# A change to a kernel

A Trainium2 kernel in raw Bass. Each change is traced through the code before it is run; then its result is given, and at the end why.

## The inputs

From the reference program:

~~~python
D_MODEL = 1024
BATCH = 1
SEQ = 256
DEPTH = 2
GMLP_GROUPS = 8
GMLP_GROUP_DIM = 64
GMLP_WIDTH = GMLP_GROUPS * GMLP_GROUP_DIM
CHUNK = 128
MLA_HEADS = 8
QK_NOPE_DIM = 64
QK_ROPE_DIM = 32
V_HEAD_DIM = 64
Q_LORA_RANK = 384
KV_LORA_RANK = 256
QK_HEAD_DIM = QK_NOPE_DIM + QK_ROPE_DIM
MLA_WIDTH = MLA_HEADS * V_HEAD_DIM
ROPE_THETA = 10000.0
Q_BLOCK = 128
IN_SPLITS = (
    GMLP_WIDTH,
    2 * GMLP_WIDTH,
    2 * GMLP_WIDTH + Q_LORA_RANK,
    2 * GMLP_WIDTH + Q_LORA_RANK + KV_LORA_RANK,
    2 * GMLP_WIDTH + Q_LORA_RANK + KV_LORA_RANK + QK_ROPE_DIM,
    2 * GMLP_WIDTH + Q_LORA_RANK + KV_LORA_RANK + QK_ROPE_DIM + D_MODEL,
)
IN_TOTAL = 2 * GMLP_WIDTH + Q_LORA_RANK + KV_LORA_RANK + QK_ROPE_DIM + 2 * D_MODEL
DENSE_FF = 2752
N_EXPERTS = 8
TOP_K = 2
EXPERT_FF = 3584
MOE_BLOCK = 128
N_DENSE = (DEPTH + 1) // 2
N_MOE = DEPTH // 2
EPS = 1e-6
kernel_name = "hybrid_gmlp_mla_moe_block"
_drawn_inputs = setup_inputs
def setup_inputs(seed: int = 0) -> dict:
    key = jax.random.key(seed)
    ks = iter(jax.random.split(key, 32))
    L, D = DEPTH, D_MODEL
    def nrm(shape, scale):
        return jax.random.normal(next(ks), shape, jnp.float32) * scale
    return {
        "x": nrm((BATCH, SEQ, D), 1.0),
        "c": nrm((BATCH, D), 1.0),
        "positions": jnp.broadcast_to(jnp.arange(SEQ, dtype=jnp.int32)[None, :], (BATCH, SEQ)),
        "ada_w": nrm((L, D, 6 * D), D ** -0.5),
        "ada_b": nrm((L, 6 * D), 0.02),
        "norm_mix_pre": 1.0 + nrm((L, D), 0.05),
        "norm_mix_post": 1.0 + nrm((L, D), 0.05),
        "norm_ffn_pre": 1.0 + nrm((L, D), 0.05),
        "norm_ffn_post": 1.0 + nrm((L, D), 0.05),
        "w_in": nrm((L, D, IN_TOTAL), D ** -0.5),
        "gmlp_ln_g": 1.0 + nrm((L, GMLP_WIDTH), 0.05),
        "gmlp_ln_b": nrm((L, GMLP_WIDTH), 0.02),
        "gmlp_ws": nrm((L, GMLP_GROUPS, CHUNK, CHUNK), CHUNK ** -0.5),
        "gmlp_bs": 1.0 + nrm((L, GMLP_GROUPS, CHUNK), 0.02),
        "mla_q_norm": 1.0 + nrm((L, Q_LORA_RANK), 0.05),
        "mla_w_uq": nrm((L, Q_LORA_RANK, MLA_HEADS * QK_HEAD_DIM), Q_LORA_RANK ** -0.5),
        "mla_kv_norm": 1.0 + nrm((L, KV_LORA_RANK), 0.05),
        "mla_w_ukv": nrm((L, KV_LORA_RANK, MLA_HEADS * (QK_NOPE_DIM + V_HEAD_DIM)), KV_LORA_RANK ** -0.5),
        "w_branch_a": nrm((L, GMLP_WIDTH, D), GMLP_WIDTH ** -0.5),
        "w_branch_b": nrm((L, MLA_WIDTH, D), MLA_WIDTH ** -0.5),
        "w_out": nrm((L, D, D), D ** -0.5),
        "ffn_w_gate": nrm((N_DENSE, D, DENSE_FF), D ** -0.5),
        "ffn_w_up": nrm((N_DENSE, D, DENSE_FF), D ** -0.5),
        "ffn_w_down": nrm((N_DENSE, DENSE_FF, D), DENSE_FF ** -0.5),
        "moe_router": nrm((N_MOE, D, N_EXPERTS), D ** -0.5),
        "moe_router_bias": nrm((N_MOE, N_EXPERTS), 0.01),
        "moe_w1": nrm((N_MOE, N_EXPERTS, D, EXPERT_FF), D ** -0.5),
        "moe_w3": nrm((N_MOE, N_EXPERTS, D, EXPERT_FF), D ** -0.5),
        "moe_w2": nrm((N_MOE, N_EXPERTS, EXPERT_FF, D), EXPERT_FF ** -0.5),
    }
def setup_inputs(seed=0):
    import zlib
    import numpy as np
    out = dict(_drawn_inputs(seed))
    spreads = {}
    factors = {'mla_q_norm': 5.888, 'gmlp_ln_b': 2.67}
    for name, (base, spread) in spreads.items():
        noise = np.random.default_rng([zlib.crc32(name.encode()), seed]).standard_normal(out[name].shape)
        drawn = base * np.exp(spread * noise) if base else spread * noise
        out[name] = __import__('jax').numpy.asarray(drawn.astype(out[name].dtype))
    for name, factor in factors.items():
        out[name] = (out[name] * factor).astype(out[name].dtype)
    return out
~~~

## The kernel

This version passes the check below. Parts that the changes do not touch are left out, as marked.

~~~python
import itertools
from contextlib import ExitStack
import numpy as np
import concourse.bass as bass
from concourse import mybir
P = 128
D = 1024
SEQ = 256
T = SEQ // P
K = D // P
L = 2
GROUPS, GDIM = 8, 64
# ... lines 13 to 23 left out
FF_TILES = [(g, c) for g, w in enumerate(FF_SIZES) for c in range((w + P - 1) // P)]
# ... lines 25 to 31 left out
GRP = 512
NG = FF_EXP // GRP
SPARE = 4
ITEMS = EXPERTS + SPARE
CH = 2048
# ... lines 37 to 70 left out
UNIT_AT = {u: i for i, u in enumerate(UNIT_ORDER)}
def mixer_chunks(l):
# ... lines 73 to 83 left out
    for name in GATE_ORDER:
        out.append((name, "w_" + name[:2], (l, int(name[2])), CH))
    out += [(f"wo{j}", "w_o", (l, j), CH) for j in range(4)]
    return [((f"m{l}." + n), t, i, e) for n, t, i, e in out]
def ffn_chunks():
    out = []
    for j, w in enumerate(FF_SIZES):
        at = FF_SIZES[:j].count(w)
        for kind in ("fg", "fu"):
# ... lines 93 to 97 left out
CHUNK = {name: s for s, (name, _, _, _) in enumerate(WEIGHTS)}
# ... lines 99 to 106 left out
def stream():
    out = [("first", 0, k) for k in range(K)]
    for s in range(PLAIN, NW):
        for a, (_, _, at) in enumerate(ADA_AT):
            if s in at:
                out.append(("ada", a, at.index(s)))
        out.append(("w", s, 0))
    return out
STREAM = stream()
RAW_OF = {(kind, n, q): r for r, (kind, n, q) in enumerate(STREAM)}
# ... lines 117 to 123 left out
def raw_ring():
    out, free, fills, last = [], [(0, slot) for slot in FIRST_PLACES], [0] * PLACES, [None] * PLACES
    turn = {slot: k for k, slot in enumerate(FIRST_PLACES)}
# ... lines 127 to 129 left out
    def take(r, slot, full):
        free.append((r + (1 if r < NR and STREAM[r][0] != "w" else HELD), slot))
        out.append((slot, full, fills[full], last[slot]))
        last[slot] = r
    for r in range(NR + ITEMS * PER_ITEM):
# ... lines 135 to 137 left out
        for z in range(2 if in_pair(r) else 1):
            if c + z in JOINS:
                free.append((-1, JOINS[c + z]))
# ... lines 141 to 154 left out
LAST_IN = [max(r for r, (s, *_) in enumerate(RING) if s == slot) for slot in range(PLACES)]
GATES = [(l, v) for l, v in ADA if v in (G_M, G_F)]
def spot(kind, g, half=1):
    if kind == "w2":
        c = 6 * (g + 1) + 4 + half
    else:
        c = 6 * g + (0 if kind == "w1" else 2) + half
    return c if c < 4 else c - 2
def item_order():
    out = []
    for g in range(NG):
        out += [(spot(kind, g, h), kind, g, h) for kind in ("w1", "w3") for h in range(2)]
        if g:
            out += [(spot("w2", g - 1, h), "w2", g - 1, h) for h in range(2)]
    return out
LAST = [(PER_ITEM - 2 + h, "w2", NG - 1, h) for h in range(2)]
# ... lines 171 to 174 left out
UNITS_ALL = EXPERTS * NG
SMALL_ITEMS = (0,) + tuple(range(LARGE, EXPERTS))
# ... lines 177 to 179 left out
def units():
    out, at = [], [0, 0]
    for n in range(UNITS_ALL):
        small = n in SMALL_AT
        item, g = divmod(at[small], NG)
        out.append(((SMALL_ITEMS if small else LARGE_ITEMS)[item], g))
        at[small] += 1
    return out
UNITS = units()
FIRST = {i: UNITS.index((i, 0)) for i in range(EXPERTS)}
FINAL = {i: UNITS.index((i, NG - 1)) for i in range(EXPERTS)}
END = EXPERTS - 1
SMALL = [i in SMALL_ITEMS for i, _ in UNITS]
N_LARGE = [SMALL[:n].count(False) for n in range(UNITS_ALL + 1)]
N_SMALL = [SMALL[:n].count(True) for n in range(UNITS_ALL + 1)]
PREPS = (0, 1, 5, 2, 6, 3, 7, 4)
PREP_OF = {i: p for p, i in enumerate(PREPS)}
PREP_AT = {i: (n, n + 1, n + 2, n + 3) for i, n in {1: 2, 5: 5, 2: 10, 6: 18, 3: 23, 7: 30, 4: 35}.items()}
SELECT_AT, ROWS_AT = ({at[z]: i for i, at in PREP_AT.items()} for z in range(2))
TURN_AT = {at[2 + h]: (i, h) for i, at in PREP_AT.items() for h in range(2)}
FINISH = sorted((i for i in range(EXPERTS) if i != END), key=FINAL.get)
FINISHED = {i: f + 1 for f, i in enumerate(FINISH)}
FINISH_AT = {FINAL[i] + 2: i for i in FINISH}
CLEAR_AT = PREP_AT[END][1] + 1
ROWS_OUT = {}
for _n in range(UNITS_ALL):
    if _n in FINISH_AT:
        ROWS_OUT[FINISH_AT[_n]] = 16 * (len(ROWS_OUT) + 1)
    if _n == CLEAR_AT:
        ROWS_OUT[END] = 16 * (len(ROWS_OUT) + 1)
ALL_ROWS = max(ROWS_OUT.values())
def same_kind_before(order, i):
# ... lines 212 to 221 stand in the diff
SPLIT_CHUNKS = [c for c in range(ITEMS * PER_ITEM) if c not in PLAIN_CHUNKS]
SPLIT_NO = {c: z for z, c in enumerate(SPLIT_CHUNKS)}
Y_BANK = (3, 5)
X_FIRST = (4, 7, 4, 7)
X_BANK = (1, 3)
CQ_BANK, KR_BANK, V_BANK, U_BANK = (0, 5), (1, 6), (2, 3), (4, 7)
FG_BANK, FU_BANK = (0, 1), (2, 7)
R_BANK = (0, 5)
GATHER_BANK = (7, 6, 1, 2)
QT_BANK, KT_BANK = (1, 2, 3, 4), (5, 6, 0, 1)
S_BANK = {0: 2, 2: 3, 3: 4, 1: 5, 4: 0, 5: 1}
PT_BANK = {0: 2, 2: 3, 3: 4, 1: 5, 4: 4, 5: 5}
BR_BANK = (0, 1, 2, 4)
GATE_BANK = {("a", 0): (6, 7), ("b", 0): (3, 7), ("a", 1): (6, 4), ("b", 1): (3, 7)}
MERGED_BANK = ((4, 6), (0, 7))
AB_BANK = ((5, 0), (1, 2))
def build(nc, A, out):
    with ExitStack() as ctx:
        def sb(name, shape, dt=f32):
            return ctx.enter_context(nc.sbuf_tensor(name, shape, dt))
        def sem(name):
            return ctx.enter_context(nc.semaphore(name))
        def place():
            return -(-nc.sbuf_base // 32) * 32
# ... lines 246 to 252 left out
        r3 = sb("r3", [P, T * D])
# ... lines 254 to 259 left out
        gate_m = sb("gate_m", [P, D])
# ... lines 261 to 272 left out
        before = sb("before", [P, P])
# ... lines 274 to 302 left out
        ps = ctx.enter_context(nc.psum_tensor("ps", [P, 8, 512], f32))
# ... lines 304 to 312 left out
        k_tok = r4[:, 0:T * HEADS * QKD].rearrange("p (t h d) -> p t h d", t=T, h=HEADS)
        pT = r3[:, 0:4 * 512].rearrange("p (u s) -> p u s", u=4)
        lat = r4[:, 0:T * LATC * P].rearrange("p (t d) -> p t d", t=T)
        S = r4[:, :].rearrange("p (u s) -> p u s", u=4)
        v_tok = r5[:, :].rearrange("p (t d) -> p t d", t=T)
        qT = r6[0:QKD, 0:HEADS * SEQ].rearrange("p (h s) -> p h s", h=HEADS)
        kT = r6[0:QKD, HEADS * SEQ:2 * HEADS * SEQ].rearrange("p (h s) -> p h s", h=HEADS)
        ln_g, ln_b = r6[:, HEADS * SEQ:HEADS * SEQ + GW], r6[:, HEADS * SEQ + GW:HEADS * SEQ + 2 * GW]
        merged = r6[:, HEADS * SEQ:2 * HEADS * SEQ].rearrange("p (t d) -> p t d", t=T)
        y_exp = r6[:, 0:T * D].rearrange("p (t d) -> p t d", t=T)
        xn = r6[:, T * D:2 * T * D].rearrange("p (t d) -> p t d", t=T)
        o_sb = xn
        x_rows = cbc
        ws = r7[:, :].rearrange("p (g t) -> p g t", g=GROUPS)
        gate_f = r7
        c_row = r7[0:1, :]
        x_scaled = r7[:, :].rearrange("p (t d) -> p t d", t=T)
        early = [r4[:, 320:320 + 2 * (QR + KVR + ROPE)], r3[:, 0:2 * GW], r6[:, 0:1344], r3[:, 1024:1024 + 2 * GW],
                 r6[:, 1344:2688], r5[:, 0:2 * GW], r6[:, 2688:4032], gate_m[:, 0:2 * GW]]
        diag = r4[:, 4 * 512 - T * P:].rearrange("p (t s) -> p t s", t=T)
        slots_i, eidx_i = r4[:, 0:P].bitcast(i32), r4[:, P:P + EXPERTS].bitcast(i32)
        tok_i = r4[:, P + EXPERTS:P + EXPERTS + T].bitcast(i32)
        ang = r4[:, 2 * P:2 * P + T * HALF].rearrange("p (t d) -> p t d", t=T)
        hs = [(r2 if g == NG - 1 else r3)[:, at:at + GRP] for g in range(NG)
              for at in [0 if g == NG - 1 else 1024 + GRP * (g % 2)]]
        h_large = r3[:, 1024:1024 + GRP]
        h_small = r3[:, 1024:1024 + GRP // 2]
        slots_s = r4[:, 768:768 + P]
        y_second = (cbc, gate_m)
        x_staged = r3[:, 0:K * P].rearrange("p (k s) -> p k s", k=K)
        y_rows = {False: r5[:, :], True: gate_m[:, 0:GRP]}
        no_rows = r3[:, 1536:1536 + GRP]
        half_rows_y = rows_y.rearrange("r (q d) -> (r q) d", q=2)
        E = EXPERTS
        def routing_tiles():
            at = [0]
            def tile(*shape):
                n = int(np.prod(shape))
                v = r4[:, 1024 + at[0]:1024 + at[0] + n]
                at[0] += n
                return v.rearrange("p (a b) -> p a b", a=shape[0]) if len(shape) == 2 else (
                    v.rearrange("p (a b c) -> p a b c", a=shape[0], b=shape[1]) if len(shape) == 3 else v)
            ex, sel, lg, rank = tile(T, E), tile(T, E), tile(T, E), tile(T, E)
            wra, wrb = tile(K, E), tile(K, E)
            at[0] += K * E
            bw, base = tile(E), tile(E)
            cmp, eq = tile(T, E, E), tile(T, E, E)
            second, ov, orank, ee, one, w3 = tile(1), tile(E), tile(E), tile(E, E), tile(SPARE, E), tile(T, SPARE, E)
            which = ee[:, 0:SPARE, :]
            info_f = tile(ITEMS + 1)
            slot_x, gate_x, over = tile(T, E), tile(T, E), tile(T, E)
            cnt, order, capx, perm = tile(E), tile(E), tile(E), tile(E, E)
            which_choice, choice_tab = tile(T, E, E), tile(T, E)
            return (ex, sel, lg, rank, wra, wrb, bw, base, cmp, eq, second, ov, orank, ee, one, w3, which, info_f, slot_x, gate_x,
# ... lines 367 to 372 left out
        def hT_small(n):
            return b_whole[0][:, 6:8, 0:P] if n == UNITS_ALL - 1 else b_whole[0][:, 4:6, 0:P]
# ... lines 375 to 429 left out
        used = sem("used")
# ... lines 431 to 455 left out
        m_gt, m_gtc, m_silu, m_hb, m_t, m_hh, m_h = (sem(n) for n in ("m_gt", "m_gtc", "m_silu", "m_hb", "m_t", "m_hh", "m_h"))
# ... lines 457 to 463 left out
        m_sm = sem("m_sm")
# ... lines 465 to 471 left out
        def _(sp):
# ... lines 473 to 499 left out
            for r, (kind, n, q) in enumerate(STREAM):
# ... lines 501 to 508 left out
                if kind == "first":
                    src, e = A["w_first"][q], CH
                elif kind == "ada":
                    l, v = ADA[n]
                    src, e = A["w_ada"][l, v, q], CH
                else:
                    _, t, (a, b), e = WEIGHTS[n]
                    src = A[t][a, b]
                sp.dma_start(raw_of(r, e), src).then_inc(raw_full[RING[r][0]], 16)
                if kind == "first":
                    early_load(q)
            def moe_load(r, kind, e, g, half):
                paired = in_pair(r)
                if paired and half:
                    return
                at = slice(0, 2 * CH) if paired else slice(half * CH, (half + 1) * CH)
                slot_free(r)
                if paired:
                    slot_free(r + 1)
                src = A["moe_" + kind]
                src = src[e, g, :, at] if isinstance(e, int) else \
                    src[bass.ds(e, 1), g, :, at].rearrange("e p n -> p (e n)")
                sp.dma_start(pair_of(r) if paired else raw_of(r), src).then_inc(raw_full[RING[r][1]], 16)
            expert = {0: 0}
            def unit_loads(n, kinds):
                for kind in kinds:
                    i, g = UNITS[n]
                    for half in range(2):
                        moe_load(NR + unit_chunk(n, kind, half), kind, expert[i], g, half)
# ... lines 538 to 551 stand in the diff
                    at = slice(half * 512, (half + 1) * 512)
                    sp.dma_start(out[0, t * P:(t + 1) * P, at], o_sb[:, t, at]).then_inc(out_done, 16)
            sp.wait_ge(route_ready, 1)
            spare = sp.value_load(info[0:1, ITEMS:ITEMS + 1], min_val=0, max_val=SPARE)
            store(0)
            with sp.If(spare > 0):
                for i in range(EXPERTS, ITEMS):
                    with sp.If(spare > i - EXPERTS):
                        item_loads(i, sp.value_load(info[0:1, i:i + 1], min_val=0, max_val=EXPERTS - 1))
                store(1)
                sp.wait_ge(out_done, 128)
            sp.wait_ge(out_done, 64)
        @block.gpsimd
        def _(pool):
            def load_ws(l):
                pool.dma_start(r7[:, :], A["ws"][l]).then_inc(ws_in, 16)
            def load_ln(l):
                pool.dma_start(ln_g, A["ln_g"][l:l + 1].to_broadcast([P, GW])).then_inc(ln_in, 16)
                pool.dma_start(ln_b, A["ln_b"][l:l + 1].to_broadcast([P, GW])).then_inc(ln_in, 16)
            def spread_gate(g, dst, s):
                pool.wait_ge(gv_ready, g + 1)
                pool.dma_start(gate_rows[g], gv[:, g, :]).then_inc(gate_out, 16)
                pool.wait_ge(gate_out, 16 * (g + 1))
                pool.dma_start(dst[:, :], gate_rows[g:g + 1].rearrange("o p k -> o (p k)").to_broadcast([P, D])).then_inc(s, 16)
            def mask_ws(l):
# ... lines 577 to 627 left out
            for dst, quarter in ((cosT, 0.25), (sinT, 0.0)):
# ... lines 629 to 632 left out
                for c, src in ((C1, ang[:, :, :]), (C2, r), (C3, r)):
                    link(pool.tensor_scalar(turn, dst[:, :, :], -c, None, ALU.mult))
                    link(pool.tensor_tensor(r, src, turn, ALU.add))
# ... lines 636 to 644 left out
            spread_gate(0, gate_m, gate_m_in)
# ... lines 646 to 648 left out
            spread_gate(2, gate_m, gate_m_in)
# ... lines 650 to 658 left out
            (ex, sel, lg, rank, wra, wrb, bw, base, cmp, eq, second, ov, orank, ee, one, w3, which, info_f, slot_x, gate_x,
# ... lines 660 to 696 left out
            for n in range(UNITS_ALL):
# ... lines 698 to 709 left out
            for t in range(T):
                for c, dst in enumerate((y_exp[:, t, :], y_second[t][:, :])):
# ... lines 712 to 716 left out
        def _(act):
# ... lines 718 to 731 left out
            def moe_hi(*chunks):
                for c in chunks:
                    if c in SPLIT_NO:
                        r, s = NR + c, split_at(c)
                        wait_full(act, r)
                        act.wait_ge(used, split_used(s - NHIGH))
                        act.activation(high_of(s), raw_of(r), ACT.Copy).then_inc(hi_done, 1)
            def item_hi(i, lo_c, hi_c):
                moe_hi(*range(i * PER_ITEM + lo_c, i * PER_ITEM + hi_c))
# ... lines 741 to 754 left out
            def square_half(src, half, acc):
                act.activation(scratch_m[:, half, :], src, ACT.Square, scale=D ** -0.5, accum_out=acc[:, half:half + 1]).then_inc(sq_done, 1)
# ... lines 757 to 806 left out
            for half in range(2):
                act.wait_ge(c_full, half + 1)
                act.activation(cbc[:, half * 512:(half + 1) * 512], ps[:, V_BANK[half], :], ACT.Silu).then_inc(cact_ready, 1)
# ... lines 810 to 931 left out
            def ffn():
# ... lines 933 to 941 left out
                for j, w in enumerate(FF_SIZES):
# ... lines 943 to 947 left out
                    for t in range(T):
                        act.activation(ff_rows(j, t), ps[:, FG_BANK[t], 0:w], ACT.Silu).then_inc(silu_done, 1)
# ... lines 950 to 983 left out
                act.wait_ge(m_gath, 2 * p + h + 1)
                owner = {6: 0, 7: 5}.get(i)
                if owner is not None:
                    act.wait_ge(used, NW + last_up_chunk(owner) + 1)
                elif small:
                    wait_emptied(act, LAST_IN[HIDDEN_AT])
                if not small and i > 1:
                    act.wait_ge(m_x, 2 * (i - 1))
                for kk in range(4):
                    k = 4 * h + kk
                    m = act.activation(x_small(i)[:, k, :] if small else x_staged[:, k, :],
                                       ps[:, 3, kk * P:kk * P + (HALF_CAP if small else P)], ACT.Identity,
                                       scale=AB[:, 3, 0, k:k + 1], bias=AB[:, 3, 1, k:k + 1])
                m.then_inc(m_xf, 1)
            def rows_hi(i, h):
                act.wait_ge(m_xf, 2 * PREP_OF[i] + h - 1)
                owner = {3: 1, 4: 2}.get(i)
                if owner is not None:
                    act.wait_ge(used, NW + last_up_chunk(owner) + 1)
                else:
                    act.wait_ge(used, NW + max(LAST_IN[TURNED_AT:]) - NR + 1)
                k = slice(4 * h, 4 * h + 4)
                act.activation(x_pair(i)[0][:, k, :], x_staged[:, k, :], ACT.Copy).then_inc(m_xh, 1)
            def hidden_hi(n):
                act.wait_ge(m_t, n + 1)
                act.activation(bTh[:, 0:4, 0:P], ps[:, 2, :].rearrange("p (c s) -> p c s", c=4), ACT.Copy).then_inc(m_hh, 1)
            def small_silu(n):
                act.activation(h_small, ps[:, 0, 0:GRP // 2], ACT.Silu).then_inc(m_silu, 1)
            def small_turned(n):
                act.wait_ge(m_t, n + 1)
                act.activation(hT_small(n), ps[:, 2, 0:GRP // 2].rearrange("p (c s) -> p c s", c=2), ACT.Copy).then_inc(m_h, 1)
            def weighted_y(i):
                small, before_ = i in SMALL_ITEMS, same_kind_before(FINISH, i)
                act.wait_ge(used, NW + unit_chunk(FINAL[i], "w2", 1) + 1)
                if before_ is not None:
                    act.wait_ge(rows_out, ROWS_OUT[before_])
                if small:
                    act.activation(y_rows[True], ps[:, 6, :], ACT.Identity, scale=held[:, i, 2:3]).then_inc(m_yc, 1)
                else:
                    act.activation(y_rows[False].rearrange("p (c s) -> p c s", c=2), ps[:, 4:6, :], ACT.Identity,
                                   scale=held[:, i, 2:3]).then_inc(m_yc, 1)
            def up_done(n, kind):
                act.wait_ge(used, NW + unit_chunk(n, kind, 1) + 1)
            def unit(n):
                i, g = UNITS[n]
                b = max(6 * n - 2, 0)
                if n:
                    moe_hi(b + 2)
                else:
                    moe_hi(3, 4)
                if n in FINISH_AT:
                    weighted_y(FINISH_AT[n])
# ... lines 1036 to 1049 stand in the diff
                if n in TURN_AT:
                    rows_scaled(*TURN_AT[n])
                moe_hi(after if n else 5)
                if n in TURN_AT and TURN_AT[n][0] in LARGE_ITEMS:
                    rows_hi(*TURN_AT[n])
                if n == UNITS_ALL - 1:
                    small_turned(n)
                if n:
                    moe_hi(after + 1)
            def spare_x(i, h):
                act.wait_ge(m_xf, i * 2 + h - 1)
                act.activation(hTh[:, 4 * h:4 * h + 4, 0:P],
                               r3[:, 512 * h:512 * h + 512].rearrange("p (k s) -> p k s", k=4), ACT.Copy).then_inc(m_xh, 1)
            def spare_hidden_hi(i, g):
                act.wait_ge(m_t, i * NG + g + 1)
                act.activation(bTh[:, hslots(g), 0:P], ps[:, 6, :].rearrange("p (c s) -> p c s", c=4), ACT.Copy).then_inc(m_hh, 1)
            def spare_item(i):
                for h in range(2):
                    spare_x(i, h)
                item_hi(i, 0, 2)
                at = [2]
                def upto_c(c):
                    item_hi(i, at[0], c + 1)
                    at[0] = max(at[0], c + 1)
                for g in range(NG):
                    c = spot("w1", g)
                    upto_c(min(c + 2, PER_ITEM - 1))
                    act.wait_ge(used, i * PER_ITEM + (NW + c + 1))
                    act.activation(hs[g], ps[:, g % 2, :], ACT.Silu).then_inc(m_silu, 1)
# ... lines 1079 to 1101 left out
            for n in range(UNITS_ALL):
# ... lines 1103 to 1123 left out
        def _(dve):
# ... lines 1125 to 1189 left out
            def upto(name, ahead=2):
                while done[0] < min(CHUNK[name] + ahead + 1, NW):
                    s = done[0]
                    for a, (_, _, at) in enumerate(ADA_AT):
# ... lines 1194 to 1203 left out
            def mean_square(src, scratch, at, width):
                return dve.scalar_tensor_tensor(scratch, src, 1.0 / width, src, ALU.mult, ALU.mult, accum_out=ms[:, at:at + 1])
# ... lines 1206 to 1313 left out
            def mixer(l):
# ... lines 1315 to 1446 left out
                if l == 0:
                    turnover(0, "m0.wo3", gate_m, gate_m_in, 0)
            def ffn():
# ... lines 1450 to 1456 left out
                for j, w in enumerate(FF_SIZES):
# ... lines 1458 to 1472 left out
            (ex, sel, lg, rank, wra, wrb, bw, base, cmp, eq, second, ov, orank, ee, one, w3, which, info_f, slot_x, gate_x,
# ... lines 1474 to 1501 left out
            mixed(2, 0, "m1.wo3", gate_m)
# ... lines 1503 to 1507 left out
            mixed(2, 1, "m1.wo3", gate_m)
# ... lines 1509 to 1566 left out
            def spare_experts():
# ... lines 1568 to 1571 left out
                for t in range(T):
                    m = dve.scalar_tensor_tensor(w3[:, t], over[:, t, :].unsqueeze(1).to_broadcast([P, SPARE, E]), 1.0 - HALF_CAP,
                                                 one, ALU.add, ALU.mult)
                link(m)
                for t in range(T):
                    m = dve.scalar_tensor_tensor(w3[:, t, 1, 0:1], second, -float(P), w3[:, t, 1, 0:1], ALU.mult, ALU.add)
                link(m)
            def spare_tables():
                link(dve.reduce_sum(pos_tab[:, :, E:ITEMS], w3, AX))
                link(dve.tensor_scalar(pos_tab[:, :, E:ITEMS], pos_tab[:, :, E:ITEMS], -1.0, None, ALU.add))
                for t in range(T):
                    m = dve.tensor_tensor(w3[:, t], gate_x[:, t, :].unsqueeze(1).to_broadcast([P, SPARE, E]), one, ALU.mult)
                link(m)
                link(dve.reduce_sum(gate_tab[:, :, E:ITEMS], w3, AX))
# ... lines 1586 to 1631 left out
                for kk in range(4):
                    k = 4 * h + kk
                    m = dve.tensor_scalar(r3[:, k * P:(k + 1) * P], ps[:, 6 if h else 7, kk * P:(kk + 1) * P],
                                          AB[:, 3, 0, k:k + 1], AB[:, 3, 1, k:k + 1], ALU.mult, ALU.add)
                m.then_inc(m_xf, 1)
            def rows_lo(i, h):
                dve.wait_ge(m_xh, 2 * (i - 1) + h + 1)
                k = slice(4 * h, 4 * h + 4)
                high, low = x_pair(i)
                dve.tensor_tensor(low[:, k, :], x_staged[:, k, :], high[:, k, :].bitcast(f32), ALU.subtract).then_inc(m_x, 1)
            def spare_x(i, h):
                dve.wait_ge(m_xh, 2 * len(LARGE_ITEMS) + 2 * (i - EXPERTS) + h + 1)
                dve.tensor_tensor(hTl[:, 4 * h:4 * h + 4, 0:P], r3[:, 512 * h:512 * h + 512].rearrange("p (k s) -> p k s", k=4),
                                  hTh[:, 4 * h:4 * h + 4, 0:P].bitcast(f32), ALU.subtract).then_inc(m_x, 1)
            def hidden(n):
                dve.wait_ge(m_silu, n + 1)
                dve.wait_ge(used, NW + unit_chunk(n, "w3", 1) + 1)
                dve.tensor_tensor(h_large, h_large, ps[:, 1, :], ALU.mult).then_inc(m_hb, 1)
            def hidden_lo(n):
                dve.wait_ge(m_hh, N_LARGE[n + 1])
                if N_LARGE[n] == 0:
                    wait_emptied(dve, LAST_IN[HIDDEN_AT])
                dve.tensor_tensor(bTl[:, 0:4, 0:P], ps[:, 2, :].rearrange("p (c s) -> p c s", c=4),
                                  bTh[:, 0:4, 0:P].bitcast(f32), ALU.subtract).then_inc(m_h, 1)
            def small_hidden(n):
                dve.wait_ge(m_silu, n + 1)
                dve.wait_ge(used, NW + unit_chunk(n, "w3", 1) + 1)
                dve.tensor_tensor(h_small, h_small, ps[:, 1, 0:GRP // 2], ALU.mult).then_inc(m_sm, 1)
            def spare_hidden(i, g):
                a = hs[g]
                dve.wait_ge(m_silu, i * NG + g + 1)
                dve.wait_ge(used, i * PER_ITEM + (NW + spot("w3", g) + 1))
                dve.tensor_tensor(a, a, ps[:, 2 + g % 2, :], ALU.mult).then_inc(m_hb, 1)
            def spare_hidden_lo(i, g):
                dve.wait_ge(m_hh, N_LARGE[UNITS_ALL] + (i - EXPERTS) * NG + g + 1)
                dve.tensor_tensor(bTl[:, hslots(g), 0:P], ps[:, 6, :].rearrange("p (c s) -> p c s", c=4),
                                  bTh[:, hslots(g), 0:P].bitcast(f32), ALU.subtract).then_inc(m_h, 1)
            def add_y(i, q, bank=7):
                ya = y_exp[:, q // 2, (q % 2) * 512:(q % 2 + 1) * 512]
                if q == 0 and i >= EXPERTS:
                    dve.wait_ge(m_acc, (i - (EXPERTS - 1)) * 4)
                dve.wait_ge(m_sc, (i - (EXPERTS - 1)) * 4 + q + 1)
                dve.tensor_tensor(ya, ya, ps[:, bank, :], ALU.add).then_inc(m_acc, 1)
            def written_rows():
                for t in range(T):
                    m = dve.tensor_scalar(lg[:, t, :], over[:, t, :], HALF_CAP - 0.5, None, ALU.is_lt)
                link(m)
                for t in range(T):
                    for c in range(K_TOP):
                        at = slice(K_TOP * t + c, K_TOP * t + c + 1)
                        link(dve.scalar_tensor_tensor(ex[:, t, :], rank[:, t, :], float(c), lg[:, t, :], ALU.is_equal, ALU.mult,
                                                      accum_out=there[:, at]))
                        m = dve.tensor_scalar(place_of[:, at], vals[:, t, 0:1], float((c - K_TOP) * SEQ), None, ALU.add)
                link(m)
                for j in range(T * K_TOP):
# ... lines 1687 to 1689 left out
            TABLES = {0: expert_ranks, 44: overflow, 45: spare_ranks, 46: spare_experts, 47: spare_tables, 48: written_rows}
            def first_x():
                for h in range(2):
                    dve.wait_ge(m_gath, h + 1)
                    for k in (4 * h, 4 * h + 1):
                        m = dve.tensor_scalar(x_small(0)[:, k, :], ps[:, GATHER_BANK[k // 2], (k % 2) * P:(k % 2) * P + HALF_CAP],
                                              AB[:, 3, 0, k:k + 1], AB[:, 3, 1, k:k + 1], ALU.mult, ALU.add)
                    m.then_inc(x0_dve, 1)
                counted()
                link(dve.tensor_copy(pg[:, :], slot_x[:, :, 0]))
                dve.wait_ge(small_ready, 2)
                for t in range(T):
                    m = one_hot(t, 1.0, True, 512)
                m.then_inc(first_hot, 1)
                gates()
                dve.tensor_scalar(vals[:, :, 3], rank[:, :, 0], float(SEQ), None, ALU.mult)
                dve.tensor_copy(vals[:, :, 2], gate_x[:, :, 0]).then_inc(v_loop, 1)
                dve.wait_ge(v_loop, 1)
            def unit(n):
                i, g = UNITS[n]
                b = max(6 * n - 2, 0)
                after = b + 6 if n else 4
                if n:
                    moe_lo(b + 2)
# ... lines 1714 to 1728 stand in the diff
                if n in TURN_AT and TURN_AT[n][0] in LARGE_ITEMS:
                    rows_lo(*TURN_AT[n])
                if n in SELECT_AT:
                    select(SELECT_AT[n])
            def spare_item(i):
                dve.wait_ge(m_gt, i - (EXPERTS - 1))
                spare_select(i)
                for h in range(2):
                    spare_gathered(i, h)
                    spare_x(i, h)
                item_lo(i, 0, 2)
                at = [2]
                def upto_c(c):
                    item_lo(i, at[0], c + 1)
                    at[0] = max(at[0], c + 1)
                for g in range(NG):
                    upto_c(spot("w1", g) + 2)
                    if g:
                        spare_hidden_lo(i, g - 1)
                    upto_c(spot("w3", g) + 2)
                    spare_hidden(i, g)
                upto_c(PER_ITEM - 2)
                spare_hidden_lo(i, NG - 1)
                upto_c(PER_ITEM - 1)
# ... lines 1753 to 1772 left out
            for n in range(UNITS_ALL):
# ... lines 1774 to 1806 left out
        def _(pe):
# ... lines 1808 to 1895 left out
            def mixer(l):
# ... lines 1897 to 1990 left out
                def scores(u):
                    t, heads = (0, range(4 * u, 4 * u + 4)) if u < 2 else (1, (2 * u - 4, 2 * u - 3))
                    keys = (t + 1) * P
                    for n, h in enumerate(heads):
# ... lines 1995 to 2190 left out
            def count(bank, dst, tiles):
                for n, (lhs, t) in enumerate(tiles):
# ... lines 2193 to 2268 left out
            def small_up(n, kind):
                i, g = UNITS[n]
                for half in range(2):
                    if kind == "w1" and g == 0 and i:
                        pe.wait_ge(m_xf, 2 * PREP_OF[i] + half - 1)
                    w = whole_part(unit_chunk(n, kind, half))
                    for kk in range(4):
                        k = 4 * half + kk
                        if kind == "w1" and n == 0 and k % 2 == 0:
                            pe.wait_ge(x0_act if k % 4 else x0_dve, half + 1)
                        m = beside(0 if kind == "w1" else 1, GRP // 2, x_small(i)[:, k, :], w, kk * GRP, k == 0, k == K - 1)
                    m.then_inc(used, 1)
            def unit_up(n, kind):
                i, g = UNITS[n]
                if SMALL[n]:
                    return small_up(n, kind)
                xh, xl = x_pair(i)
                bank = 0 if kind == "w1" else 1
                for half in range(2):
                    if kind == "w1" and g == 0:
                        pe.wait_ge(m_x, 2 * (i - 1) + half + 1)
                    wh, wl = moe_part(unit_chunk(n, kind, half))
                    for kk in range(4):
                        k = 4 * half + kk
                        w = slice(kk * GRP, (kk + 1) * GRP)
                        m = three(ps[:, bank, :], xh[:, k, :], xl[:, k, :], wh[:, w], wl[:, w], k == 0, k == K - 1)
                    m.then_inc(used, 1)
            def unit_turn(n):
                if SMALL[n]:
                    pe.wait_ge(m_sm, N_SMALL[n + 1])
                else:
                    pe.wait_ge(m_hb, N_LARGE[n + 1])
                src = h_small if SMALL[n] else h_large
                for c in range(2 if SMALL[n] else 4):
                    m = pe.transpose(ps[:, 2, c * P:(c + 1) * P], src[:, c * P:(c + 1) * P], ident[:, :])
                m.then_inc(m_t, 1)
            def unit_down(n, turn_next=False):
                i, g = UNITS[n]
                small = SMALL[n]
                if g == 0:
                    before_ = same_kind_before(FINISH + [END], i)
                    if before_ is not None:
                        pe.wait_ge(m_yc, FINISHED[before_])
                    elif not small:
                        pe.wait_ge(idx_ready, 3)
                pe.wait_ge(m_h, n + 1)
                if small:
                    for half in range(2):
                        w = whole_part(unit_chunk(n, "w2", half))
                        for cc in range(2):
                            m = beside(6, GRP, hT_small(n)[:, cc, half * HALF_CAP:(half + 1) * HALF_CAP], w, cc * D,
                                       g == 0 and half == 0 and cc == 0, g == NG - 1 and half == 1 and cc == 1)
                        m.then_inc(used, 1)
                        if turn_next and half == 0:
                            unit_turn(n + 1)
                    return
                for half in range(2):
                    wh, wl = moe_part(unit_chunk(n, "w2", half))
                    for cc, q in itertools.product(range(2), range(2)):
                        c = 2 * half + cc
                        w = slice(cc * D + q * 512, cc * D + (q + 1) * 512)
                        first, final = g == 0 and c == 0, g == NG - 1 and c == 3
                        m = three(ps[:, 4 + q, :], bTh[:, c, 0:P], bTl[:, c, 0:P], wh[:, w], wl[:, w], first, final)
                    m.then_inc(used, 1)
                    if turn_next and half == 0:
# ... lines 2334 to 2342 stand in the diff
                    slot_rows(0)
                if n in ROWS_AT:
                    slot_rows(ROWS_AT[n])
                if n in TURN_AT:
                    turn_rows(*TURN_AT[n])
                if (i, g) == (END, 3):
                    pe.wait_ge(m_xf, 2 * EXPERTS - 2)
# ... lines 2350 to 2355 stand in the diff
                if n:
                    unit_down(n - 1, turn_next=n == UNITS_ALL - 1)
            def spare_item(i):
                def up(kind, g):
                    for half in range(2):
                        if kind == "w1" and g == 0:
                            pe.wait_ge(m_x, 2 * len(LARGE_ITEMS) + 2 * (i - EXPERTS) + half + 1)
                        wh, wl = part(i, spot(kind, g, half))
                        for kk in range(4):
                            k = 4 * half + kk
                            w = slice(kk * GRP, (kk + 1) * GRP)
                            m = three(ps[:, (0 if kind == "w1" else 2) + g % 2, :], hTh[:, k, 0:P], hTl[:, k, 0:P],
                                      wh[:, w], wl[:, w], k == 0, k == K - 1)
                        m.then_inc(used, 1)
                pe.wait_ge(m_pos, i + 1)
                pe.wait_ge(m_acc, (i - (EXPERTS - 1)) * 4)
                gather(i, 0)
                gather(i, 1, 6)
                for g in range(NG):
                    up("w1", g)
                    if g:
                        spare_turn(i, g - 1)
                    if g == 3:
                        for t in range(T):
                            m = pe.transpose(ps[:, 7, t * P:(t + 1) * P], r4[:, 256 + t * P:256 + (t + 1) * P], ident[:, :])
                        m.then_inc(m_gt, 1)
                    up("w3", g)
                    if g:
                        spare_down(i, g - 1, turn_next=g == NG - 1)
            def spare_turn(i, g):
                pe.wait_ge(m_hb, N_LARGE[UNITS_ALL] + (i - EXPERTS) * NG + g + 1)
# ... lines 2387 to 2389 left out
            def spare_down(i, g, turn_next=False, last=False):
                pe.wait_ge(m_h, i * NG + g + 1)
                for half in range(2):
                    wh, wl = part(i, PER_ITEM - 2 + half if g == NG - 1 else spot("w2", g, half))
# ... lines 2394 to 2427 left out
            for n in range(UNITS_ALL):
                unit(n)
            unit_down(UNITS_ALL - 1)
# ... lines 2431 to 2451 left out
def lay_out(i):
# ... lines 2453 to 2469 left out
    up = lambda w: np.ascontiguousarray(
        w[0].reshape(EXPERTS, 2, 4, P, NG, GRP).transpose(0, 4, 3, 1, 2, 5)).reshape(EXPERTS, NG, P, 2 * CH)
# ... lines 2472 to 2506 left out
~~~

## The check

Each version is built for the chip and then run in the instruction-level simulator with its race detector on. The run must end, and the outputs must be finite and agree with the reference within bounds. A version can fail by a data race, a semaphore race, a deadlock, NaN or inf, wrong values, a read of memory that it has not written, or a refusal by the build. The simulator fills memory that was never written with NaN and refuses most reads of bytes that still belong to an earlier tile.

## Change 1, to the kernel above

~~~diff
--- before.py
+++ after.py
@@ -212,10 +212,24 @@
     j = order.index(i)
     kin = [o for o in order[:j] if (o in SMALL_ITEMS) == (i in SMALL_ITEMS)]
     return kin[-1] if kin else None
+DEFER_FROM = 9
+DEFER = [DEFER_FROM <= n < UNITS_ALL - 1 and SMALL[n] and not SMALL[n - 1] and not SMALL[n + 1] for n in range(UNITS_ALL)]
+AFTER_DEFER = [n > 0 and DEFER[n - 1] for n in range(UNITS_ALL)]
+def product_order():
+    out = []
+    for n in range(UNITS_ALL):
+        if not AFTER_DEFER[n]:
+            out.append((n, "w1"))
+        out.append((n, "w3"))
+        if DEFER[n]:
+            out.append((n + 1, "w1"))
+        if n:
+            out.append((n - 1, "w2"))
+    return out + [(UNITS_ALL - 1, "w2")]
+PRODUCTS = product_order()
+CHUNK_AT = {product: 2 * z for z, product in enumerate(PRODUCTS)}
 def unit_chunk(n, kind, half):
-    if kind == "w2":
-        n += 1
-    return max(6 * n - 2, 0) + {"w1": 0, "w3": 2, "w2": 4 if n < UNITS_ALL else 0}[kind] + half
+    return CHUNK_AT[n, kind] + half
 def last_up_chunk(i):
     return unit_chunk(FINAL[i], "w3", 1)
 PLAIN_CHUNKS = {unit_chunk(n, kind, half) for n in range(UNITS_ALL) if SMALL[n] for kind in ("w1", "w3", "w2") for half in range(2)}
@@ -538,14 +552,12 @@
             def item_loads(i, e):
                 for c, kind, g, half in item_order() + LAST:
                     moe_load(NR + i * PER_ITEM + c, kind, e, g, half)
-            for n, (i, g) in enumerate(UNITS):
-                if g == 0 and i:
+            for n, kind in PRODUCTS:
+                i, g = UNITS[n]
+                if g == 0 and i and kind == "w1":
                     sp.wait_ge(experts_ready, 1)
                     expert[i] = sp.value_load(info[0:1, i:i + 1], min_val=0, max_val=EXPERTS - 1)
-                unit_loads(n, ("w1", "w3"))
-                if n:
-                    unit_loads(n - 1, ("w2",))
-            unit_loads(UNITS_ALL - 1, ("w2",))
+                unit_loads(n, (kind,))
             def store(n):
                 for i, (t, half) in enumerate(((1, 0), (1, 1), (0, 0), (0, 1))):
                     sp.wait_ge(o_done, 4 * n + i + 1)
@@ -1036,14 +1048,18 @@
                 if n:
                     moe_hi(b + 3)
                     moe_hi(b + 4)
-                    (small_turned if SMALL[n - 1] else hidden_hi)(n - 1)
-                    moe_hi(b + 5)
+                    if not DEFER[n]:
+                        (small_turned if SMALL[n - 1] else hidden_hi)(n - 1)
+                        moe_hi(b + 5)
                 after = b + 6 if n else 4
                 up_done(n, "w1")
                 if SMALL[n]:
                     small_silu(n)
                 else:
                     act.activation(h_large, ps[:, 0, :], ACT.Silu).then_inc(m_silu, 1)
+                if DEFER[n]:
+                    moe_hi(b + 5)
+                    hidden_hi(n - 1)
                 if (i, g) == (END, 3):
                     act.wait_ge(m_gt, 1)
                     act.activation(r4[:, 512:512 + SEQ], ps[:, 3, 0:SEQ], ACT.Copy).then_inc(m_gtc, 1)
@@ -1714,15 +1730,19 @@
                 moe_lo(b + 3)
                 if n:
                     moe_lo(b + 4)
-                    if not SMALL[n - 1]:
+                    if not SMALL[n - 1] and not DEFER[n]:
                         hidden_lo(n - 1)
                     moe_lo(b + 5)
+                if DEFER[n]:
+                    small_hidden(n)
+                    hidden_lo(n - 1)
                 if n == 1:
                     rows(0)
                 if n in ROWS_AT:
                     rows(ROWS_AT[n])
                 moe_lo(after)
-                (small_hidden if SMALL[n] else hidden)(n)
+                if not DEFER[n]:
+                    (small_hidden if SMALL[n] else hidden)(n)
                 moe_lo(after + 1)
                 if n in TABLES:
                     TABLES[n]()
@@ -2334,9 +2354,15 @@
                         unit_turn(n + 1)
             def unit(n):
                 i, g = UNITS[n]
-                if n:
+                if n and not AFTER_DEFER[n]:
                     pe.wait_ge(m_silu, n)
-                unit_up(n, "w1")
+                if AFTER_DEFER[n]:
+                    unit_down(n - 2)
+                else:
+                    unit_up(n, "w1")
+                if DEFER[n]:
+                    pe.wait_ge(m_hb, N_LARGE[n])
+                    unit_up(n, "w3")
                 if n:
                     unit_turn(n - 1)
                 if n == 1:
@@ -2350,6 +2376,10 @@
                     for t in range(T):
                         m = pe.transpose(ps[:, 3, t * P:(t + 1) * P], r4[:, 256 + t * P:256 + (t + 1) * P], ident[:, :])
                     m.then_inc(m_gt, 1)
+                if DEFER[n]:
+                    pe.wait_ge(m_silu, n + 1)
+                    unit_up(n + 1, "w1")
+                    return
                 unit_up(n, "w3")
                 if n == 1:
                     pe.wait_ge(ov_ready, 1)
~~~

### Trace

**Step 1. The hunks, in order.**
- Hunk 1: adds `DEFER_FROM = 9`, `DEFER`, `AFTER_DEFER`, `PRODUCTS` and `CHUNK_AT`. `unit_chunk` now reads `CHUNK_AT`, which sets weight chunk numbers, ring slots and the `used` thresholds.
- Hunk 2: the SP weight loads follow `PRODUCTS`; the `experts_ready` wait is tied to the `w1` product.
- Hunk 3: in a deferred unit, ACT runs `small_silu(n)` before `hidden_hi(n - 1)` and moves `moe_hi(b + 5)`. Touches `h_small`, PSUM bank 0, bank 2, `bTh`, `m_silu`, `m_hh`.
- Hunk 4: in a deferred unit, DVE runs `small_hidden(n)` before `hidden_lo(n - 1)`. Touches `h_small`, bank 1, bank 2, `bTl`, `m_sm`, `m_h`.
- Hunk 5: PE in unit n+1 issues `unit_down(n - 1)` (written there as `n - 2`) where `w1` stood. PE in deferred n waits `m_hb` and issues `w3(n)` before `unit_turn(n - 1)`.
- Hunk 6: PE in deferred n waits `m_silu >= n + 1`, issues `w1(n + 1)` and returns.

**Step 2. Do the chunk numbers match PE's order?** Undeferred: n=0 gives w1 at 0 and w3 at 2; n=1 gives 4, 6, then w2(0) at 8. The old formula gives the same. The last product is index 167, chunk 334, and the old value was 6*56-2 = 334. For a deferred n, `PRODUCTS` lists w1(n), w3(n), w1(n+1), w2(n-1), w3(n+1), w2(n). PE issues w1(n), w3(n), w1(n+1), then in unit n+1 `unit_down(n-1)`, `unit_up(n+1,"w3")`, `unit_down(n)`. The orders agree, so the `used` thresholds mean the right products. SP loads in that order too, and an item's w1 still comes before its w3, so `expert[i]` is set in time.

**Step 3. Does any deferred unit exist?** It needs a small unit n >= 9 between two large ones. `SMALL_AT` is left out. `NG` is 3584/512 = 7, so there are 56 units. Large item 1 has its preparation at units 2 to 5 and small item 5 at 5 to 8, while later large and small preparations alternate (10, 18, 23, 30, 35), so the kinds are interleaved. The exact first index cannot be read from the page; the new branches have meaning only where such units occur. Take n as one, with n-1 and n+1 large.

**Step 4. Bank 0.** w1(n) follows `pe.wait_ge(m_silu, n)`, so silu(n-1) has read the bank. w1(n+1) follows `pe.wait_ge(m_silu, n + 1)`, so `small_silu(n)` has read it. Unit n+1 drops its own wait, which that one replaces. Unit n+2 cannot follow a deferred unit directly, since n+1 is large, and it waits `m_silu >= n + 2`. Bank 0 is ordered.

**Step 5. Bank 1.** w3(n) overwrites what `hidden(n-1)` multiplies by. The old order put `unit_turn(n-1)`, with its `m_hb` wait, in front of w3(n). The new line `pe.wait_ge(m_hb, N_LARGE[n])` stands in for it, since N_LARGE[n] counts n-1. w3(n+1) comes after `unit_turn(n)`, which waits `m_sm >= N_SMALL[n + 1]`. Bank 1 holds.

**Step 6. Bank 2.** `unit_turn(n-1)` comes after `unit_down(n-2)` at the end of unit n-1, which waits `m_h >= n - 1`. `unit_turn(n)` comes after `unit_down(n-1)`, which waits `m_h >= n`, and that requires `hidden_lo(n-1)`, itself after `hidden_hi(n-1)` by `m_hh`. So turn(n) does not overwrite bank 2 early, and the increments of `m_h` from DVE and ACT come one at a time.

**Step 7. The hidden buffer: is it free when `small_silu(n)` writes?** The definitions are `h_large = r3[:, 1024:1024 + GRP]` and `h_small = r3[:, 1024:1024 + GRP // 2]`. Columns 1024 to 1279 of `r3` belong to both; the diff does not move either.

Before the change, ACT ran `hidden_hi(n-1)` first, whose `act.wait_ge(m_t, n)` proves that `unit_turn(n-1)` has finished reading `h_large`. Only then came `small_silu(n)`. That wait also served as the write-after-read guard of the shared columns.

After the change, with `DEFER[n]`, ACT skips `hidden_hi(n-1)` and does `up_done(n, "w1")`, which is `used >= NW + unit_chunk(n,"w1",1) + 1`, then `small_silu(n)` writing `r3[:, 1024:1280]`. Its one named wait is met once w1(n) completes. On PE, w1(n) is followed by the `m_hb` wait, all of w3(n), and only then `unit_turn(n-1)`, whose source is `src = h_large`. The transposes therefore come after the increment that released ACT, and nothing makes ACT wait for `m_t >= n`.

**Step 8. Could another ACT wait give that order?** Ahead of the silu stand `moe_hi(b + 2)`, `(b + 3)` and `(b + 4)`, with b = 6n-2. Those wait on raw fills and on `used` counts. `used` is raised by products only, never by `unit_turn`. A `used` count proving turn(n-1) complete would have to come from a product after it, at the earliest w1(n+1). But PE reaches w1(n+1) only after `m_silu >= n + 1`, which this very silu raises. So no wait in front of the silu can prove the transposes done without a cycle. `weighted_y` uses counts of products finished earlier. The suspicion stands.

**Step 9. Other accesses to the same columns.** `hidden(n-1)` on DVE updates `h_large` in place and raises `m_hb`. w1(n) waits for `m_silu >= n` but not for `m_hb`, so ACT's silu can be released while `hidden(n-1)` is still pending: a second unordered pair. DVE's `small_hidden(n)` waits `used` for w3(n), which precedes turn(n-1) on PE, so its write is also unordered with the transposes. The skill's architecture overview says engines run in parallel and synchronize only through semaphores, and calls unsynced access to the same memory a hazard.

**Step 10. Does a hang come first?** PE waits for `m_hb` from `hidden(n-1)`, issued by DVE in unit n-1, and for `m_silu` n+1 from ACT after w1(n). ACT's `hidden_hi(n-1)` needs `m_t >= n`, and PE issues that turn before the `m_silu` wait. DVE's `small_hidden(n)` needs w3(n), before the turn. `moe_lo(b + 5)` needs `moe_hi(b + 5)`, which ACT does after the silu. The printed waits close no cycle; the conversion ring itself (`split_used`, `NHIGH`) is left out.

**Step 11. Weighing.** The shared `r3` columns are written by ACT for unit n with no order against PE's transposes of unit n-1, on every schedule of a deferred unit. Values would also be spoiled, since the first 256 hidden columns of the large unit would be replaced, but the race detector meets the unordered accesses first. The forecast is a data race in SBUF.

Verdict before the run: it fails with a data race (chance of passing: 4 in 100).

### Result

The version failed with a data race.

~~~text
RaceCondition: Single-core race (core 0)
WRITE(r3) without proper synchronization with prior op READ(r3) which is PE instruction #2946, but this WRITE is only synchronized with PE instructions through #2929.
Prior Instruction I-10296 :  PE Matmult wait:S[m_hb]>=2 out=[dt.float32@ps_set+1024:[[4096, 128], [1, 128]]] in=[dt.float32@ident_set:[[128, 128], [1, 128]], dt.float32@r3_set+1024:[[2048, 128], [1, 128]]] start_tensor_calc=True stop_tensor_calc=True is_transpose=True tile_size=(128, 128) tile_position=(0, 0) 
Current Instruction I-2799 : ACT Activation wait:S[used]>=145 out=[dt.float32@r3_set+1024:[[2048, 128], [1, 256]]] in=[dt.float32@ps_set:[[4096, 128], [1, 256]], 0, 1, 0] func=ActivationFunctionType.Silu  update:S[m_silu]++1
~~~

## Trying a fix

Step 7 found this fault. The WRITE(r3) at 1024 is `small_silu(n)`, released by `used>=145`. PE #2946 is the first transpose of `unit_turn(n - 1)`, waiting `m_hb>=2`, and ACT is ordered only through #2929. ACT needs `m_t >= n`, which also orders step 9's pairs.

~~~diff
--- before.py
+++ after.py
@@ -1054,4 +1054,6 @@
                 after = b + 6 if n else 4
                 up_done(n, "w1")
+                if DEFER[n]:
+                    act.wait_ge(m_t, n)
                 if SMALL[n]:
                     small_silu(n)
~~~

The `m_t` wait puts the silu after the transposes and, through `m_hb`, after `hidden(n - 1)`; `small_hidden(n)` follows by `m_silu`. PE issues that turn before it waits for `m_silu >= n + 1`, so the new wait closes no cycle, and w1(n + 1) still precedes w2(n - 1). The remaining risk is a second fault in the left-out conversion ring or row preparation, where w1(n + 1) may now need data or slots earlier. Chance of passing: 77 in 100.

The patched version passed the check.

The patched version passed; it was not run on a chip. The wait cures the fault: it puts the silu behind the transposes' reads of the shared columns. The order of products stays as the change set it. What it gives up is the silu of a deferred unit running beside w3(n). Issuing `unit_turn(n - 1)` before w3(n) on PE, with the same `m_t` wait, is another place to mend; it was not run.

## Why change 1 failed

The rule that decides the case is that only semaphores order the engines, as the architecture overview of the Trainium skill has it, so where one engine reads bytes through one view and another engine then writes them through a second, a wait or a chain of waits must lead from the last read to the write. Before the change that wait was `act.wait_ge(m_t, n + 1)` in `hidden_hi`, called for unit n-1 ahead of the silu. A chip would be exposed too (not run): early silu values could replace up to half of the large unit's hidden columns, 256 of 512.

The trace in hindsight. Step 7 decided it, and step 8 rightly shows that a `used` count cannot stand in for `m_t`. Its sentence that no wait in front of the silu can prove the transposes done without a cycle goes too far if it is read to cover any wait: `act.wait_ge(m_t, n)` proves them done, and the patched version ended. Step 3 left open whether a deferred unit exists; the run settles that. The further pairs of step 9 were not reported, and the `m_t` wait orders both: the transposes follow `hidden(n - 1)` through `m_hb`, and `small_hidden(n)` follows the silu through `m_silu`. Step 10 left the conversion ring open, because its lines are left out; the patched version ends with the same product order, so no hang lay behind the race. The spoiled values of step 11 are possible, but no run showed them.

To carry over. When a change moves a write ahead of another instruction on the same engine, list the waits that stood in front of it, and check whether one of them was the write's only proof that another engine had finished reading an overlapping view.
